# A change to a kernel

A Trainium2 kernel in Tile. Each change is traced through the code before it is run; then its result is given, and at the end why.

## The inputs

From the reference program:

~~~python
D_MODEL = 1024
BATCH = 1
SEQ = 512
DEPTH = 2
GRID_W = 64
CTX_LEN = 256
ROPE_BASE = 10000.0
LN_EPS = 1e-6
RMS_EPS = 1e-6
RET_HEADS = 4
RET_HEAD_DIM = 128
RET_WIDTH = RET_HEADS * RET_HEAD_DIM
RET_CHUNK = 128
MLA_HEADS = 4
MLA_Q_RANK = 384
MLA_KV_RANK = 256
MLA_NOPE = 128
MLA_ROPE = 64
MLA_V = 128
MLA_WIDTH = MLA_HEADS * MLA_V
ATTN_BLOCK = 128
LRU_WIDTH = 512
LRU_BLOCKS = 8
LRU_BLOCK = LRU_WIDTH // LRU_BLOCKS
LRU_C = 8.0
LRU_CONV = 4
SSD_HEADS = 8
SSD_HEAD_DIM = 64
SSD_WIDTH = SSD_HEADS * SSD_HEAD_DIM
SSD_GROUPS = 2
SSD_STATE = 128
SSD_CONV = 4
SSD_CHUNK = 128
SSD_XBC = SSD_WIDTH + 2 * SSD_GROUPS * SSD_STATE
N_BRANCH = 4
BRANCH_WIDTH = 512
D_FF = 2816
FFN_CONV = 3
DEEPNORM_ALPHA = (2 * DEPTH) ** 0.25
DEEPNORM_BETA = (8 * DEPTH) ** -0.25
IN_SPLITS = (N_BRANCH * D_MODEL, RET_WIDTH, RET_WIDTH, RET_WIDTH, RET_WIDTH, MLA_Q_RANK, MLA_KV_RANK, MLA_ROPE, LRU_WIDTH, LRU_WIDTH, SSD_WIDTH, SSD_XBC, 2 * SSD_HEADS)
IN_WIDTH = sum(IN_SPLITS)
~~~

The reference program's inputs, by name, type and shape:

~~~text
x: float32 [1, 512, 1024]
c: float32 [1, 1024]
ctx: float32 [1, 256, 1024]
c_ctx: float32 [1024]
ada_w: float32 [2, 1024, 6144]
ada_b: float32 [2, 6144]
w_in: float32 [2, 1024, 9424]
ret_decay: float32 [2, 2, 4]
ret_gn_w: float32 [2, 512]
ret_gn_b: float32 [2, 512]
mla_q_norm: float32 [2, 384]
mla_w_uq: float32 [2, 384, 768]
mla_kv_norm: float32 [2, 256]
mla_w_ukv: float32 [2, 256, 1024]
lru_conv_w: float32 [2, 4, 512]
lru_conv_b: float32 [2, 512]
lru_gate_w: float32 [2, 2, 2, 8, 64, 64]
lru_gate_b: float32 [2, 2, 2, 512]
lru_lambda: float32 [2, 2, 512]
ssd_conv_w: float32 [2, 4, 1024]
ssd_conv_b: float32 [2, 1024]
ssd_dt_bias: float32 [2, 2, 8]
ssd_a_log: float32 [2, 2, 8]
ssd_d: float32 [2, 8]
ssd_norm_w: float32 [2, 512]
w_branch: float32 [2, 4, 512, 1024]
w_out: float32 [2, 1024, 1024]
ln1_w: float32 [2, 1024]
ln1_b: float32 [2, 1024]
ffn_w_up: float32 [2, 1024, 5632]
ffn_conv_w: float32 [2, 3, 5632]
ffn_conv_b: float32 [2, 5632]
ffn_w_down: float32 [2, 2816, 1024]
ln2_w: float32 [2, 1024]
ln2_b: float32 [2, 1024]
~~~

## The kernel

This version passes the check below. Parts that the changes do not touch are left out, as marked.

~~~python
import numpy as np
import concourse.bass as bass
import concourse.tile as tile
from concourse import mybir
F32 = mybir.dt.float32
F32R = mybir.dt.float32r
AF = mybir.ActivationFunctionType
ALU = mybir.AluOpType
AX = mybir.AxisListType
PSUM = bass.MemoryType.PSUM
DRAM = bass.MemoryType.DRAM
P = 128
D = 1024
DEPTH = 2
SEQ = 512
CTX = 256
T = CTX + SEQ
NT = T // P
D_FF = 2816
NF = D_FF // P
LN_EPS = 1e-6
RMS_EPS = 1e-6
ALPHA = (2 * DEPTH) ** 0.25
RET_SCALE = 128 ** -0.5
MLA_SCALE = 192 ** -0.5
# ... lines 26 to 42 stand in the diff
_PO = {}
_n = 0
for _name, _w in (("gn_w", 4), ("gn_b", 4), ("qn", 3), ("kvn", 2), ("lcw", 16), ("lcb", 4), ("lgb", 16), ("lam", 8), ("scw", 32), ("scb", 8), ("snw", 4), ("fcw", 132), ("fcb", 44)):
    _PO[_name] = (_n, _w)
    _n += _w
NPV = _n
NPR = 48
TCOPT = dict(schedule_with_timeline_sim=False)
def MARK(nc, name):
    pass
def trunk(tc, xin, cc, const, pv, pr, rows, ada_b, ada_w, w_in, w_uq, w_ukv, w_lg, w_br, w_out, w_up, w_dn, out):
    nc = tc.nc
    uid = [0]
    def nm(p):
        uid[0] += 1
        return f"{p}{uid[0]}"
    from contextlib import ExitStack
    with ExitStack() as ctx:
        E = ctx.enter_context
        cp = E(tc.tile_pool(name="cp", bufs=1))
        lp = E(tc.tile_pool(name="lp", bufs=1))
        sm = E(tc.tile_pool(name="sm", bufs=4))
        tp = E(tc.tile_pool(name="tp", bufs=4))
        wp = E(tc.tile_pool(name="wp", bufs=3))
# ... lines 67 to 71 left out
        act, dve, pool, pe, sy = nc.scalar, nc.vector, nc.gpsimd, nc.tensor, nc.sync
        def S(dt=F32, w=T):
            return cur[-1].tile([P, w], dt, tag="q" if w == 512 and len(cur) == 2 else "s", name=nm("s"), **({"bufs": N_HALF} if w == 512 and len(cur) == 2 else {}))
        def G():
            return pg.tile([P, 512], F32, tag="g", name=nm("g"))
        def C():
            return pc.tile([P, 512], F32, tag="c", name=nm("c"))
# ... lines 79 to 85 stand in the diff
            if s2 is None:
                dve.tensor_scalar(out=o, in0=a, scalar1=s1, scalar2=None, op0=op0)
            else:
                dve.tensor_scalar(out=o, in0=a, scalar1=s1, scalar2=s2, op0=op0, op1=op1)
        def stt(o, a, s, b, op0, op1):
            dve.scalar_tensor_tensor(out=o, in0=a, scalar=s, in1=b, op0=op0, op1=op1)
        MUL, ADD, SUB, MAX, MIN = ALU.mult, ALU.add, ALU.subtract, ALU.max, ALU.min
        cst = cp.tile([P, NCONST], F32, name="cst")
        sy.dma_start(out=cst, in_=const)
        def K(name):
            o, w = _CO[name]
            return cst[:, o:o + w]
        ident = K("ident")
        cosr = K("cosr").rearrange("p (a o b) -> p a o b", a=4, o=1)
# ... lines 100 to 118 stand in the diff
            if shape is None:
                return hi, lo
            a, b = shape
            return (hi[:, 0:f].rearrange("p (a b) -> p a b", a=a), lo[:, 0:f].rearrange("p (a b) -> p a b", a=a))
        def split(src, hi, lo):
            act.copy(hi, src)
# ... lines 125 to 129 left out
        def fm(wh, wl, nk, x, segs):
            res = []
            for off, n in segs:
                ps = G()
                for k in range(nk):
                    xh, xl = x[k]
                    mm3(ps[:, 0:n], wh[:, k, :], wl[:, k, :], xh[:, off:off + n], xl[:, off:off + n], k == 0, k == nk - 1)
                res.append((ps, off, n))
            return res
        def tm(units, cols, x, pairs):
            ps = {p: G().rearrange("p (a b) -> p a b", a=2) for p in pairs}
            nk_all = sum(n for _, n in units)
            k = 0
            for (wh, wl), n in units:
                for kk in range(n):
                    xh, xl = x[k]
                    for p in pairs:
                        for a in range(2):
                            t0 = (2 * p + a) * P
                            o = ps[p][:, a, 0:cols]
                            sh, sl = xh[:, t0:t0 + P], xl[:, t0:t0 + P]
                            wkh, wkl = wh[:, kk, :], wl[:, kk, :]
                            first = k == 0 and a == 0
                            last = k == nk_all - 1 and a == 1
                            pe.matmul(o, lhsT=sh, rhs=wkh, start=first, stop=False, skip_group_check=True)
                            pe.matmul(o, lhsT=sl, rhs=wkh, start=False, stop=False, skip_group_check=True)
                            pe.matmul(o, lhsT=sh, rhs=wkl, start=False, stop=last, skip_group_check=True)
                    k += 1
            return ps
# ... lines 159 to 174 left out
        sy.dma_start(out=cct, in_=cc)
# ... lines 176 to 178 left out
        sc = cp.tile([P, 8, 4], F32R, name="sc")
        ts(cth, cth, 0.5, MUL)
        sc32 = cth.rearrange("p (a b) -> p a b", a=8)
        act.copy(sc[:, :, 0:2], sc32)
        tt(sc[:, :, 2:4], sc32, sc[:, :, 0:2].bitcast(F32), SUB)
        modc = [cp.tile([P, 4, 2, 8], F32, name=f"modc{l}") for l in range(DEPTH)]
# ... lines 185 to 200 stand in the diff
                    continue
                wh, wl = unit(ada_w[l, b, u], shape=(2, 512))
                for kk in range(2):
# ... lines 204 to 210 stand in the diff
            if vec in MODV:
                for j in range(4):
                    pe.matmul(p2[:, 2 * j:2 * j + 2], lhsT=r5[:, j * P:(j + 1) * P], rhs=sel[0:5, :], start=j == 0, stop=j == 3, skip_group_check=True)
                o = modc[l][:, MODV[vec], :, 4 * half:4 * half + 4]
                i = p2[:, 0:8].rearrange("p (j s) -> p s j", s=2)
                if vec in (1, 4):
                    ts(o, i, 1.0, ADD)
                else:
# ... lines 219 to 225 stand in the diff
            for b in blocks:
                ada_block(l, b)
                yield
        def drain(g, n=10 ** 9):
            for _ in range(n):
                if next(g, "end") == "end":
                    return
        def ln_stats(halves, eps=LN_EPS):
# ... lines 234 to 238 left out
            rs = small(2, "rs")
# ... lines 240 to 242 left out
        def to_hT(l, which, pair, xh, hT):
            strm = 1 if pair == 0 else 0
            t0 = 2 * pair * P
            mc = modc[l]
            for kp in range(4):
                ps = C().rearrange("p (k a b) -> p k a b", k=2, a=2)
                for k2 in range(2):
                    k = 2 * kp + k2
                    for a in range(2):
                        pe.transpose(ps[:, k2, a, :], xh[a][k // 4][:, (k % 4) * P:(k % 4 + 1) * P], ident)
                for k2 in range(2):
                    k = 2 * kp + k2
                    tmp = T256()
                    pk = ps[:, k2, :, :].rearrange("p a b -> p (a b)")
                    if k2:
                        ts(tmp, pk, mc[:, 2 * which + 1, strm, k:k + 1], MUL, mc[:, 2 * which, strm, k:k + 1], ADD)
                    else:
                        act.activation(out=tmp, in_=pk, func=AF.Identity, bias=mc[:, 2 * which, strm, k:k + 1], scale=mc[:, 2 * which + 1, strm, k:k + 1])
                    split(tmp, hT[k][0][:, t0:t0 + 256], hT[k][1][:, t0:t0 + 256])
        def new_hT():
            return [(hp.tile([P, T], F32R, tag="h", name=nm("hh")), hp.tile([P, T], F32R, tag="h", name=nm("hl"))) for _ in range(8)]
        def normalise(halves, dst, on_act=False):
# ... lines 265 to 273 left out
        def load_gate(l, which, s):
            bc = {}
# ... lines 276 to 278 left out
            return bc
        def load_bc(l, which):
            bc = load_gate(l, which, 0)
            for i, n in enumerate("wb"):
                for h in range(2):
                    t = S(w=512)
# ... lines 285 to 305 stand in the diff
                    tt(m[h], m[h], bc["w", h], MUL)
                    tt(m[h], m[h], bc["b", h], ADD)
                    sy.dma_start(out=dst[t][:, 512 * h:512 * (h + 1)], in_=m[h])
                if again:
                    x = [S(w=512), S(w=512)]
                    normalise(m, x, True)
                    xs.append(x)
            return xs
        def pair_of(t, p):
            with tc.high_priority(offset=100):
                hi, lo = T256(F32R, "v"), T256(F32R, "v")
                split(t[:, 2 * p * P:(2 * p + 2) * P], hi, lo)
            return [(hi[:, a * P:(a + 1) * P], lo[:, a * P:(a + 1) * P]) for a in range(2)]
        def tm_whole(w, nk, x, p):
# ... lines 320 to 327 stand in the diff
            return ps
        def tm_wide(units, nk, xsl):
            ps = [[G(), G()] for _ in range(2)]
            for k in range(nk):
                wh, wl = units(k)
                x = xsl(k)
                for a in range(2):
                    xh, xl = x[a]
                    for h in range(2):
                        cs = slice(512 * h, 512 * (h + 1))
# ... lines 338 to 341 left out
        def conv(ps, dst, wcol, bcol, taps):
            left = (taps - 1) // 2
            for p, off, n in ps:
                act.activation(out=dst[:, off:off + n], in_=p[:, 0:n], func=AF.Identity, bias=bcol, scale=wcol(left))
                for k in range(taps):
                    s = k - left
                    if s == 0:
                        continue
                    a, b = max(0, -s), n - max(0, s)
# ... lines 351 to 359 stand in the diff
                return v[:, o + a:o + (w if b is None else b)]
            q["V"] = V
# ... lines 362 to 364 left out
            u = small(16, "z")
# ... lines 366 to 421 stand in the diff
            qp = (1, 2, 0) if full else (1, 2)
            qq, kk, vv, gg = {}, {}, {}, {}
            def project(dst, h, pairs):
                us = [(unit(W(), shape=(4, 256)), 4) for _ in range(2)]
                ps = tm(us, 256, hT, pairs)
# ... lines 427 to 430 left out
            def gate(h):
                wh, wl = unit(W(), shape=(8, 128))
# ... lines 433 to 437 left out
            def core(h):
# ... lines 439 to 485 left out
                for c0, cn in ((2, 4),) + (((0, 2),) if full else ()):
# ... lines 487 to 515 left out
                    cs = slice(c0 * P, (c0 + cn) * P)
                    t = S(w=512)
                    act.activation(out=t[:, 0:cn * P], in_=yT[:, 0:cn * P], func=AF.Identity, bias=q["gn"][:, 4 + h:5 + h], scale=q["gn"][:, h:h + 1])
                    tt(gs[:, cs], gs[:, cs], t[:, 0:cn * P], MUL)
                    split(gs[:, cs], oT[0][:, cs], oT[1][:, cs])
                outs.append(oT)
            both = (1, 2, 0)
# ... lines 523 to 528 stand in the diff
            core(0)
# ... lines 530 to 539 left out
        def mla_proj(q, W, hT, full, lat, kr, dt):
# ... lines 541 to 583 left out
            for name, src, nk, ps_, vn in (("kv", b, 2, (1, 2, 0), "kvn"), ("q", a, 3, qp, "qn")):
                for k in range(nk):
                    hi, lo = S(F32R), S(F32R)
                    lat[name, k] = (hi, lo)
                    for grp in ((1, 2), (0,)):
                        if grp[0] not in ps_:
                            continue
                        ps = C()
                        for i, p in enumerate(grp):
                            for t in range(2):
                                j = 2 * i + t
                                pe.transpose(ps[:, j * P:(j + 1) * P], src[p][:, t, k * P:(k + 1) * P], ident)
                        n = 2 * len(grp) * P
# ... lines 597 to 626 stand in the diff
            segs = [SEG_L] + ([SEG_C] if full else [])
            ql = [lat["q", k] for k in range(3)]
            kl = [lat["kv", k] for k in range(2)]
            qn = []
            for u in range(2):
                wh, wl = unit(WQ(u), 768, shape=(6, 128))
                for j in range(2):
                    t = S()
                    for ps, off, n in fm(wh[:, 3 * j:3 * j + 3, :], wl[:, 3 * j:3 * j + 3, :], 3, ql, segs):
                        act.copy(t[:, off:off + n], ps[:, 0:n])
# ... lines 637 to 689 stand in the diff
                    for gi, t in enumerate(grp):
                        qs = slice(t * P, (t + 1) * P)
                        ksegs = [SEG_L, SEG_C] if t >= 2 else [SEG_C]
                        sps = []
                        mx = small(2, "mx")
# ... lines 695 to 701 stand in the diff
                            tt(mx[:, 0:1], mx[:, 0:1], mx[:, 1:2], MAX)
                        ts(mx[:, 0:1], mx[:, 0:1], -MLA_SCALE, MUL)
                        pr_ = S()
                        sums = small(2, "sums")
                        for i, (ps, off, n) in enumerate(sps):
                            act.activation(out=pr_[:, off:off + n], in_=ps[:, 0:n], func=AF.Exp, bias=mx[:, 0:1], scale=MLA_SCALE, accum_out=sums[:, i:i + 1])
# ... lines 708 to 731 left out
        def lru(q, W, WG, hT, full, outs):
# ... lines 733 to 735 left out
            gm = None
            for f in range(4):
                wh, wl = unit(W(), shape=(8, 128))
# ... lines 739 to 741 left out
                wh, wl = unit(W(), shape=(8, 128))
                gps = fm(wh, wl, 8, hT, ([SEG_C] if full else []) + [SEG_L])
                gg, t = S(), S()
                for p, off, n in gps:
                    act.copy(gg[:, off:off + n], p[:, 0:n])
                act.activation(out=t[:, osl], in_=gg[:, osl], func=AF.Square)
                ts(t[:, osl], t[:, osl], 0.044715, MUL, 1.0, ADD)
                tt(t[:, osl], t[:, osl], gg[:, osl], MUL)
                act.activation(out=t[:, osl], in_=t[:, osl], func=AF.Tanh, scale=GELU_C)
# ... lines 751 to 758 stand in the diff
                    t0, t1, a_, = S(), S(), S()
                    for g, dst in ((0, t0), (1, t1)):
                        i = 4 * (f % 2) + 2 * d + g
                        j = 8 * d + 4 * g + f
                        for off, n in (SEG_C, SEG_L):
                            z = C()
# ... lines 765 to 789 left out
        def ssd(q, W, hT, dt, full, outs):
# ... lines 791 to 797 left out
            tt(x3, dt, q["dtb"].rearrange("p (o x) -> p o x", o=1).to_broadcast([P, 6, 16]), ADD)
            exp_negabs(e, x, 96)
            log1p_of(lgp, e, 96)
            stt(dtt.rearrange("p c x o -> p (c x o)"), x, 0.0, lgp, MAX, ADD)
            dA3 = dA.rearrange("p (c x) -> p c x", c=6)
            tt(dA3, dt2, q["a"].to_broadcast([P, 6, 16]), MUL)
# ... lines 804 to 811 stand in the diff
            cdec = lp.tile([P, 6, 16, 1], F32, tag="cdec", name=nm("cdec"))
            wst = lp.tile([P, 6, 16, 1], F32, tag="wst", name=nm("wst"))
            eac = lp.tile([P, 6, 16, 1], F32, tag="eac", name=nm("eac"))
            w3 = wst.rearrange("p c x o -> p c (x o)")
            tt(w3, ps, ac, SUB)
            act.activation(out=cdec.rearrange("p c x o -> p c (x o)"), in_=ps, func=AF.Exp)
# ... lines 818 to 831 stand in the diff
                def xbc(i, segs):
                    wh, wl = unit(W(), shape=(8, 128))
                    ps = fm(wh, wl, 8, hT, segs)
                    u, t = S(), S()
                    conv(ps, u, lambda k: scw[:, 8 * k + i:8 * k + i + 1], scw[:, 32 + i:33 + i], 4)
                    sl = slice(segs[0][0], T)
# ... lines 838 to 867 left out
                for d, order in ((0, (0, 1, 2, 3, 4, 5)), (1, (1, 0, 5, 4, 3, 2))):
# ... lines 869 to 871 left out
                    for i, c in enumerate(order[:-1]):
# ... lines 873 to 880 left out
                        else:
                            src = sd[c // 3][:, c % 3, :]
# ... lines 883 to 887 left out
                for hl in range(4):
# ... lines 889 to 891 left out
                    gm = []
                    for d in range(2):
                        col = 8 * d + h
                        for s_ in range(2):
                            tt(xd[:, d, 3 * s_:3 * s_ + 3, :], xt[s_][:, :, hc], dtt[:, 3 * s_:3 * s_ + 3, col, :].to_broadcast([P, 3, 64]), MUL)
                        L = S()
# ... lines 898 to 906 stand in the diff
                        act.activation(out=L[:, sl], in_=L[:, sl], func=AF.Exp)
                        tt(L[:, sl], L[:, sl], cb[d].rearrange("p a b -> p (a b)")[:, sl], MUL)
                        gm.append(L3)
                    ps = C()[:, 0:384].rearrange("p (a b) -> p a b", a=6)
# ... lines 911 to 913 left out
                    for s_ in range(2):
                        c0 = max(3 * s_, qch[0])
# ... lines 916 to 993 left out
        def phase(n):
            cur[:] = [None] * (n - 1) + [None]
            cm = tc.tile_pool(name=nm("ph"), bufs=(N_SLOT, N_SLOT_FF)[n - 1], reuse_waits="tile")
# ... lines 997 to 999 left out
        res = [xin[t * P:(t + 1) * P, :] for t in range(NT)]
# ... lines 1001 to 1012 left out
        first = {p: first_pair(p) for p in (1, 2, 0)}
# ... lines 1014 to 1017 left out
        prep = layer_prep(0)
        from itertools import chain
        ada_rest = chain(ada_all(0, (4, 5, 8, 9, 6, 7, 10, 11)), ada_all(1, (2, 3, 0, 1, 4, 5, 8, 9, 6, 7, 10, 11)))
        for l in range(DEPTH):
# ... lines 1022 to 1044 left out
                        credit[0] = min(credit[0], 0.0)
            def queue(b, o, first=False, last=False):
                fill.append(merge(WGate(b), WBr(b), hT, o, acc, first, last, full))
            ro, mo, so, lo_, lat, kr = [], [], [], [], {}, []
            dt = lp.tile([P, 6, 16], F32, tag="dt", name=nm("dt"))
            MARK(nc, f"ret{l}")
            mp = mla_proj(prep, W, hT, full, lat, kr, dt)
            fill.append(mp)
            weave(retention(prep, W, hT, full, ro))
            if mp in fill:
                fill.remove(mp)
            queue(0, ro, first=True)
            MARK(nc, f"mlaproj{l}")
            credit[0] = 0.0
            weave(F_MLAP for _ in mp)
            MARK(nc, f"mlacore{l}")
            weave(mla_core(prep, lambda u: w_uq[l, u], lambda u: w_ukv[l, u], lat, kr, full, mo))
            queue(1, mo)
            MARK(nc, f"ssd{l}")
            weave(ssd(prep, W, hT, dt, full, so))
            queue(3, so)
            MARK(nc, f"lru{l}")
            weave(lru(prep, W, lambda u: w_lg[l, u], hT, full, lo_))
            queue(2, lo_, last=True)
            MARK(nc, f"rest{l}")
            weave(iter([1e9]))
            MARK(nc, f"wout{l}")
# ... lines 1072 to 1087 stand in the diff
            V = prep["V"]
            segs = [SEG_L] + ([SEG_C] if full else [])
            sv = [None] * NF
            def up(i, pieces):
                if sv[i] is None:
                    sv[i] = S()
# ... lines 1094 to 1101 stand in the diff
                            t = S(w=512)
                            act.activation(out=t[:, 0:n], in_=g[:, 0:n], func=AF.Tanh)
                            stt(g[:, 0:n], t[:, 0:n], 1.0, g[:, 0:n], ADD, MUL)
                            gs.append(g)
# ... lines 1106 to 1117 stand in the diff
            if full:
                hT = new_hT()
            for p in pairs:
                if p == 0:
                    bc.update(load_gate(l, 1, 1))
# ... lines 1123 to 1130 stand in the diff
            ph.__exit__(None, None, None)
# ... lines 1132 to 1138 stand in the diff
    def put(name, a):
        o, w = _CO[name]
        c[:a.shape[0], o:o + w] = a
    i = np.arange(P)
    put("ident", np.eye(P, dtype=f))
    for dim, cn, sn in ((128, "cosr", "sinr"), (64, "cosm", "sinm")):
# ... lines 1145 to 1151 left out
    put("posf", np.maximum(d, 0))
    put("posb", np.maximum(-d, 0))
    put("mu", d >= 0)
    put("ml", d <= 0)
# ... lines 1156 to 1161 stand in the diff
    a = {k: np.asarray(v) for k, v in inputs.items()}
    L = DEPTH
# ... lines 1164 to 1184 left out
        pvs.append(np.concatenate([col(g[n]) for n in ("ret_gn_w", "ret_gn_b", "mla_q_norm", "mla_kv_norm", "lru_conv_w", "lru_conv_b", "lru_gate_b", "lru_lambda", "ssd_conv_w", "ssd_conv_b", "ssd_norm_w")] + [col(fcw), col(g["ffn_conv_b"])], 1))
# ... lines 1186 to 1225 left out
        lg = np.zeros((4, 2, 2, P, P), np.float32)
# ... lines 1227 to 1229 left out
        lg = lg.reshape(2, 8, P, P).transpose(0, 2, 1, 3).reshape(2, P, 1024)
# ... lines 1231 to 1258 left out
~~~

## The check

Each version is built for the chip and then run in the instruction-level simulator with its race detector on. The run must end, and the outputs must be finite and agree with the reference within bounds. A version can fail by a data race, a semaphore race, a deadlock, NaN or inf, wrong values, a read of memory that it has not written, or a refusal by the build. The simulator fills memory that was never written with NaN and refuses most reads of bytes that still belong to an earlier tile. Tile gives a tile its slot at its first write; tiles of one tag take their slots in the order in which the code first writes them, while other ready work may be reordered; a deadlock over slots is found when the kernel is built. The race detector takes semaphore waits and drains, with what follows from them, as order. Queue order serves between TensorE's matmuls and transposes, except in the row-tile case below; on another engine it does not order a compute instruction's write after an earlier compute instruction's read, whatever the distance. It also counts as data races, when nothing orders them, two engines on one PSUM bank and 32-partition quadrant, reads included; two matmuls from different row tiles of one tiling mode into one bank and quadrant; and two Pool instructions in which different Q7 cores both read or both write the same 16 partitions, the cores being counted from each operand's start partition. A wait on an engine's compute instruction covers its earlier compute instructions. Most reads of SBUF or PSUM bytes last written under another tensor's name are refused, padding included.

## Change 1, to the kernel above

~~~diff
--- before.py
+++ after.py
@@ -26,17 +26,20 @@
 GELU_C = (2.0 / np.pi) ** 0.5
 SEG_C = (0, CTX)
 SEG_L = (CTX, SEQ)
-N_SLOT = 27
+N_T = 4
+N_O = 6
+N_WL = 7
+N_WH = 4
+N_SLOT = 26
 F_RET, F_MLAP, F_MLAU, F_MLAC = 16, 40, 40, 0
 F_SSD0, F_SSDS, F_SSDH, F_SSDI, F_LRU = 0, 10, 10, 10, 10
 N_SLOT_FF = 22
-N_HALF = 10
-N_UP = 3
-O_UP = 500
+N_HALF = 8
+N_EARLY = (6, 6)
 WHOLE = (2, 0)
 _CO = {}
 _n = 0
-for _name, _w in (("ident", 128), ("cosr", 256), ("sinr", 256), ("cosm", 128), ("sinm", 128), ("posf", 128), ("posb", 128), ("mu", 128), ("ml", 128), ("rowf", 128), ("rowb", 128), ("col", 2), ("sel", 2)):
+for _name, _w in (("ident", 128), ("cosr", 256), ("sinr", 256), ("cosm", 128), ("sinm", 128), ("posf", 128), ("posb", 128), ("mu", 128), ("ml", 128), ("rowf", 128), ("rowb", 128), ("col", 2), ("sel", 2), ("two", 16)):
     _CO[_name] = (_n, _w)
     _n += _w
 NCONST = _n
@@ -79,7 +82,9 @@
         def small(n, tag="sm", dt=F32):
             return sm.tile([P, n], dt, tag=tag, name=nm(tag))
         def T256(dt=F32, tag="t"):
-            return tp.tile([P, 256], dt, tag=tag, name=nm("t"), bufs=3 if tag == "t" else 4)
+            return tp.tile([P, 256], dt, tag=tag, name=nm("t"), bufs=N_T if tag == "t" else 4)
+        def O():
+            return tp.tile([P, 512], F32, tag="o", name=nm("o"), bufs=N_O)
         def tt(o, a, b, op):
             dve.tensor_tensor(out=o, in0=a, in1=b, op=op)
         def ts(o, a, s1, op0, s2=None, op1=None):
@@ -100,19 +105,22 @@
         sinr = K("sinr").rearrange("p (a o b) -> p a o b", a=4, o=1)
         cosm = K("cosm").rearrange("p (a o b) -> p a o b", a=4, o=1)
         sinm = K("sinm").rearrange("p (a o b) -> p a o b", a=4, o=1)
-        identr = cp.tile([16, 16], F32R, name="identr")
-        act.copy(identr, ident[0:16, 0:16])
+        two = cp.tile([48, 16], F32R, name="two")
+        act.copy(two, K("two")[0:48, :])
         nhalf = cp.tile([P, 16], F32, name="nhalf")
         dve.memset(nhalf, -0.5)
         def rpow(o, a):
             pool.tensor_tensor(out=o, in0=a, in1=nhalf[:, 0:a.shape[-1]], op=ALU.pow)
+        def whole(ap, f=1024):
+            t = wp.tile([P, 1024], F32R, tag="wl", name=nm("wl"), bufs=N_WL)
+            sy.dma_start(out=t.bitcast(F32)[:, 0:f], in_=ap[:, 0:f])
+            return t
         def unit(ap, f=1024, shape=None):
             with tc.high_priority(offset=100):
-                raw = wp.tile([P, 1024], F32, tag="wr", name=nm("wr"))
-                sy.dma_start(out=raw[:, 0:f], in_=ap[:, 0:f])
-                hi = wp.tile([P, 1024], F32R, tag="wh", name=nm("wh"))
+                lo = whole(ap, f)
+                raw = lo.bitcast(F32)
+                hi = wp.tile([P, 1024], F32R, tag="wh", name=nm("wh"), bufs=N_WH)
                 act.copy(hi[:, 0:f], raw[:, 0:f])
-                lo = wp.tile([P, 1024], F32R, tag="wl", name=nm("wl"))
                 for c in range(0, f, 512):
                     e = min(f, c + 512)
                     tt(lo[:, c:e], raw[:, c:e], hi[:, c:e].bitcast(F32), SUB)
@@ -185,16 +193,15 @@
         modr = [dp.tile([2, 2, 2, 512], F32, name=f"modr{l}") for l in range(DEPTH)]
         sel = K("sel")
         MODV = {0: 0, 1: 1, 3: 2, 4: 3}
-        def ada_block(l, b, whole=False):
-            r5 = sm.tile([5, 512], F32, tag="row", name=nm("r5"), bufs=2)
-            if whole:
+        def ada_block(l, b, unsplit=False):
+            r5 = O()[0:5, :]
+            if unsplit:
                 dve.memset(r5, 0.0)
             sy.dma_start(out=r5[4:5, :], in_=ada_b[l:l + 1, b * 512:(b + 1) * 512])
             ps = G()
             for u in range(4):
-                if whole:
-                    raw = wp.tile([P, 1024], F32, tag="wr", name=nm("wr"))
-                    sy.dma_start(out=raw, in_=ada_w[l, b, u])
+                if unsplit:
+                    raw = whole(ada_w[l, b, u]).bitcast(F32)
                     for kk in range(2):
                         k = 2 * u + kk
                         pe.matmul(ps[0:2, :], lhsT=sc32[:, k, :], rhs=raw[:, kk * 512:(kk + 1) * 512], start=k == 0, stop=k == 7)
@@ -204,7 +211,7 @@
                     k = 2 * u + kk
                     pe.matmul(ps[0:4, :], lhsT=sc[:, k, :], rhs=wh[:, kk, :], start=k == 0, stop=False)
                     pe.matmul(ps[0:4, :], lhsT=sc[:, k, :], rhs=wl[:, kk, :], start=False, stop=k == 7)
-            nr = 2 if whole else 4
+            nr = 2 if unsplit else 4
             act.copy(r5[0:nr, :], ps[0:nr, :])
             vec, half = b // 2, b % 2
             p2 = C()
@@ -219,7 +226,7 @@
                     dve.tensor_copy(o, i)
             else:
                 pe.matmul(p2[0:2, :], lhsT=sel[0:5, :], rhs=r5, start=True, stop=True)
-                g2 = sm.tile([2, 512], F32, tag="row", name=nm("g2"), bufs=2)
+                g2 = O()[0:2, :]
                 act.activation(out=g2, in_=p2[0:2, :], func=AF.Copy, scale=0.5 if vec == 2 else 1.0)
                 sy.dma_start(out=modr[l][0 if vec == 2 else 1, :, half, :], in_=g2)
         def ada_all(l, blocks):
@@ -285,21 +292,26 @@
                     sy.dma_start(out=t, in_=rows[l, 2 * which + i:2 * which + i + 1, 512 * h:512 * (h + 1)].to_broadcast([P, 512]))
                     bc[n, h] = t
             return bc
-        def post_norm(pair, ps, res, bc, dst, again):
+        def load_res(pair, res):
+            rs = {}
+            for a in range(2):
+                for h in range(2):
+                    r = rs[a, h] = S(w=512)
+                    sy.dma_start(out=r, in_=res[2 * pair + a][:, 512 * h:512 * (h + 1)])
+            return rs
+        def post_norm(pair, ps, rs, bc, dst, again):
             s = 1 if pair == 0 else 0
             o = {}
             with tc.high_priority(offset=600):
                 for a in range(2):
                     for h in range(2):
-                        o[a, h] = tp.tile([P, 512], F32, tag="o", name=nm("o"), bufs=6)
+                        o[a, h] = O()
                         tt(o[a, h], ps[a][h], bc["g", s, h], MUL)
             xs = []
             for a in range(2):
                 t = 2 * pair + a
                 for h in range(2):
-                    r = S(w=512)
-                    sy.dma_start(out=r, in_=res[t][:, 512 * h:512 * (h + 1)])
-                    stt(o[a, h], r, ALPHA, o[a, h], MUL, ADD)
+                    stt(o[a, h], rs[a, h], ALPHA, o[a, h], MUL, ADD)
                 m = [o[a, 0], o[a, 1]]
                 normalise(m, m, True)
                 for h in range(2):
@@ -320,8 +332,7 @@
             ps = [[G(), G()] for _ in range(2)]
             for k in range(nk):
                 with tc.high_priority(offset=100):
-                    raw = wp.tile([P, 1024], F32, tag="wr", name=nm("wr"))
-                    sy.dma_start(out=raw, in_=w(k))
+                    raw = whole(w(k)).bitcast(F32)
                 for a in range(2):
                     for h in range(2):
                         pe.matmul(ps[a][h], lhsT=x[k][:, (2 * p + a) * P:(2 * p + a + 1) * P], rhs=raw[:, 512 * h:512 * (h + 1)], start=k == 0, stop=k == nk - 1)
@@ -351,9 +362,9 @@
                     stt(dst[:, off + a:off + b], p[:, a + s:b + s], wcol(k), dst[:, off + a:off + b], MUL, ADD)
         def layer_prep(l):
             q = {}
-            v = lp.tile([P, NPV], F32, tag="pv", name=nm("pv"))
+            v = lp.tile([P, NPV], F32, tag=f"pv{l}", name=nm("pv"))
             sy.dma_start(out=v, in_=pv[l])
-            r = lp.tile([P, NPR], F32, tag="pr", name=nm("pr"))
+            r = lp.tile([P, NPR], F32, tag=f"pr{l}", name=nm("pr"))
             sy.dma_start(out=r, in_=pr[l:l + 1, :].to_broadcast([P, NPR]))
             def V(name, a=0, b=None):
                 o, w = _PO[name]
@@ -366,56 +377,39 @@
             exp_negabs(u, z, 16)
             lgp = small(16, "z")
             log1p_of(lgp, u, 16)
-            lg = lp.tile([P, 8], F32, tag="lgr", name=nm("lgr"))
+            lg = lp.tile([P, 8], F32, tag=f"lgr{l}", name=nm("lgr"))
             stt(lg, z[:, 0:8], 0.0, lgp[:, 0:8], MIN, SUB)
             spv = small(16, "z")
             ts(spv[:, 0:8], z[:, 8:16], -1.0, MUL, 0.0, MAX)
             tt(spv[:, 0:8], spv[:, 0:8], lgp[:, 8:16], ADD)
-            l4 = lp.tile([P, 16], F32, tag="l4", name=nm("l4"))
+            l4 = lp.tile([P, 16], F32, tag=f"l4{l}", name=nm("l4"))
             ts(l4[:, 0:8], spv[:, 0:8], -4.0, MUL)
             ts(l4[:, 8:16], spv[:, 0:8], 4.0, MUL)
             q["l4"] = l4
-            gb = lp.tile([P, 16], F32, tag="gb", name=nm("gb"))
+            gb = lp.tile([P, 16], F32, tag=f"gb{l}", name=nm("gb"))
             ts(gb, V("lgb"), 0.5, MUL)
             q["gb"] = gb
             q["lg"] = lg
-            gn = lp.tile([P, 8], F32, tag="gn", name=nm("gn"))
+            gn = lp.tile([P, 8], F32, tag=f"gn{l}", name=nm("gn"))
             o = _PO["gn_w"][0]
             ts(gn, v[:, o:o + 8], 0.5, MUL)
             q["gn"] = gn
-            scw = lp.tile([P, 40], F32, tag="scw", name=nm("scw"))
+            scw = lp.tile([P, 40], F32, tag=f"scw{l}", name=nm("scw"))
             o = _PO["scw"][0]
             ts(scw, v[:, o:o + 40], 0.5, MUL)
             q["scw"] = scw
-            fcg = lp.tile([P, 88], F32, tag="fcg", name=nm("fcg"))
+            fcg = lp.tile([P, 88], F32, tag=f"fcg{l}", name=nm("fcg"))
             ts(fcg[:, 0:66], V("fcw", 0, 66), 0.5, MUL)
             ts(fcg[:, 66:88], V("fcb", 0, 22), 0.5, MUL)
             q["fcg"] = fcg
             q["dtb"] = r[:, 8:24]
-            a = lp.tile([P, 1, 16], F32, tag="sa", name=nm("sa"))
+            a = lp.tile([P, 1, 16], F32, tag=f"sa{l}", name=nm("sa"))
             act.activation(out=a[:, 0, :], in_=r[:, 24:40], func=AF.Exp)
             ts(a[:, 0, :], a[:, 0, :], -1.0, MUL)
             q["a"] = a
             q["dskip"] = r[:, 40:48]
             return q
         def retention(q, W, hT, full, outs):
-            lg = q["lg"]
-            dm = S(w=512).rearrange("p (a b) -> p a b", a=4)
-            qd = [S(w=512).rearrange("p (a o b) -> p a o b", a=4, o=1) for _ in range(2)]
-            kd = lp.tile([P, 8], F32, tag="kd", name=nm("kd"))
-            cd = lp.tile([P, 8], F32, tag="cd", name=nm("cd"))
-            for h in range(4):
-                t = T256()
-                act.activation(out=t[:, 0:P], in_=K("posf"), func=AF.Exp, scale=lg[:, h:h + 1])
-                act.activation(out=t[:, P:256], in_=K("posb"), func=AF.Exp, scale=lg[:, 4 + h:5 + h])
-                stt(t[:, 0:P], t[:, 0:P], RET_SCALE, K("mu"), MUL, MUL)
-                stt(t[:, P:256], t[:, P:256], RET_SCALE, K("ml"), MUL, MUL)
-                tt(dm[:, h, :], t[:, 0:P], t[:, P:256], ADD)
-                for d, rn in ((0, "rowf"), (1, "rowb")):
-                    act.activation(out=qd[d][:, h, 0, :], in_=K(rn), func=AF.Exp, scale=lg[:, 4 * d + h:4 * d + h + 1])
-                    act.activation(out=kd[:, 4 * d + h:4 * d + h + 1], in_=K("col")[:, d:d + 1], func=AF.Exp, scale=lg[:, 4 * d + h:4 * d + h + 1])
-            ts(kd, kd, RET_SCALE, MUL)
-            act.activation(out=cd, in_=lg, func=AF.Exp, scale=128.0)
             toks = list(range(NT))
             qch = toks if full else toks[2:]
             V = q["V"]
@@ -523,6 +517,23 @@
             project(qq, 0, qp)
             gate(0)
             gate(1)
+            lg = q["lg"]
+            dm = S(w=512).rearrange("p (a b) -> p a b", a=4)
+            qd = [S(w=512).rearrange("p (a o b) -> p a o b", a=4, o=1) for _ in range(2)]
+            kd = lp.tile([P, 8], F32, tag="kd", name=nm("kd"))
+            cd = lp.tile([P, 8], F32, tag="cd", name=nm("cd"))
+            for h in range(4):
+                t = T256()
+                act.activation(out=t[:, 0:P], in_=K("posf"), func=AF.Exp, scale=lg[:, h:h + 1])
+                act.activation(out=t[:, P:256], in_=K("posb"), func=AF.Exp, scale=lg[:, 4 + h:5 + h])
+                stt(t[:, 0:P], t[:, 0:P], RET_SCALE, K("mu"), MUL, MUL)
+                stt(t[:, P:256], t[:, P:256], RET_SCALE, K("ml"), MUL, MUL)
+                tt(dm[:, h, :], t[:, 0:P], t[:, P:256], ADD)
+                for d, rn in ((0, "rowf"), (1, "rowb")):
+                    act.activation(out=qd[d][:, h, 0, :], in_=K(rn), func=AF.Exp, scale=lg[:, 4 * d + h:4 * d + h + 1])
+                    act.activation(out=kd[:, 4 * d + h:4 * d + h + 1], in_=K("col")[:, d:d + 1], func=AF.Exp, scale=lg[:, 4 * d + h:4 * d + h + 1])
+            ts(kd, kd, RET_SCALE, MUL)
+            act.activation(out=cd, in_=lg, func=AF.Exp, scale=128.0)
             project(kk, 0, both)
             project(vv, 0, both)
             yield 0
@@ -597,30 +608,28 @@
                         o = 2 * grp[0] * P
                         act.activation(out=hi[:, o:o + n], in_=ps[:, 0:n], func=AF.Copy, scale=V(vn, k, k + 1))
                         stt(lo[:, o:o + n], ps[:, 0:n], V(vn, k, k + 1), hi[:, o:o + n].bitcast(F32), MUL, SUB)
-            kA, kB = S(), S()
+            kh, kl = S(F32R), S(F32R)
             for p in (1, 2, 0):
-                z = S(w=512).rearrange("p (a b) -> p a b", a=2)
-                dve.memset(z, 0.0)
                 src = b[p][:, :, 256:320]
+                z = T256()
+                z4 = z.rearrange("p (a d b) -> p a d b", a=2, d=2)
                 if p:
-                    m = T256().rearrange("p (c a b) -> p c a b", c=4, a=2)
+                    m = T256().rearrange("p (c a o b) -> p c a o b", c=4, a=2, o=1)
                     cs, sn = cosm[:, 2 * p - 2:2 * p, 0, :], sinm[:, 2 * p - 2:2 * p, 0, :]
                     x1, x2 = src[:, :, 0:32], src[:, :, 32:64]
-                    tt(m[:, 0], x1, cs, MUL)
-                    tt(m[:, 1], x2, sn, MUL)
-                    tt(m[:, 2], x1, sn, MUL)
-                    tt(m[:, 3], x2, cs, MUL)
-                    tt(z[:, :, 64:96], m[:, 0], m[:, 1], SUB)
-                    tt(z[:, :, 96:128], m[:, 2], m[:, 3], ADD)
+                    for i, (x, y) in enumerate(((x1, cs), (x2, sn), (x1, sn), (x2, cs))):
+                        tt(m[:, i, :, 0, :], x, y, MUL)
+                    m = [m[:, i].to_broadcast([P, 2, 2, 32]) for i in range(4)]
+                    tt(z4[:, :, :, 0:32], m[0], m[1], SUB)
+                    tt(z4[:, :, :, 32:64], m[2], m[3], ADD)
                 else:
-                    dve.tensor_copy(z[:, :, 64:128], src)
+                    dve.tensor_copy(z4, src.rearrange("p a (o b) -> p a o b", o=1).to_broadcast([P, 2, 2, 64]))
                 ps = C()
                 for t in range(2):
-                    pe.transpose(ps[:, t * P:(t + 1) * P], z[:, t, 64:192], ident)
-                    pe.transpose(ps[:, (2 + t) * P:(3 + t) * P], z[:, t, 0:128], ident)
-                act.copy(kA[:, 2 * p * P:(2 * p + 2) * P], ps[:, 0:256])
-                act.copy(kB[:, 2 * p * P:(2 * p + 2) * P], ps[:, 256:512])
-            kr += [kA, kB]
+                    pe.transpose(ps[:, t * P:(t + 1) * P], z[:, t * P:(t + 1) * P], ident)
+                act.copy(kh[:, 2 * p * P:(2 * p + 2) * P], ps[:, 0:256])
+                tt(kl[:, 2 * p * P:(2 * p + 2) * P], ps[:, 0:256], kh[:, 2 * p * P:(2 * p + 2) * P].bitcast(F32), SUB)
+            kr += [kh, kl]
             yield 0
         def mla_core(q, WQ, WK, lat, kr, full, outs):
             qp = (1, 2, 0) if full else (1, 2)
@@ -637,53 +646,57 @@
                     qn.append(t)
             us = [(unit(WQ(2), 768, shape=(3, 256)), 3)]
             ps = tm(us, 256, ql, qp)
-            qr = [S(), S()]
+            qr = [S(F32R) for _ in range(4)]
             for p in qp:
-                x = S(w=512).rearrange("p (a h b) -> p a h b", a=2, h=4)
-                pv_ = ps[p].rearrange("p a (h b) -> p a h b", h=4)
+                x = [S(w=512) for _ in range(2)]
+                x4 = [t.rearrange("p (h d b) -> p h d b", h=4, d=2) for t in x]
+                pv_ = ps[p].rearrange("p a (h o b) -> p a h o b", h=4, o=1)
                 if p:
                     cs = cosm[:, 2 * p - 2:2 * p, :, :].to_broadcast([P, 2, 4, 32])
                     sn = sinm[:, 2 * p - 2:2 * p, :, :].to_broadcast([P, 2, 4, 32])
-                    x1, x2 = pv_[:, :, :, 0:32], pv_[:, :, :, 32:64]
-                    m = T256().rearrange("p (a h b) -> p a h b", a=2, h=4)
-                    m2 = T256().rearrange("p (a h b) -> p a h b", a=2, h=4)
-                    tt(m, x1, cs, MUL)
-                    tt(m2, x2, sn, MUL)
-                    tt(x[:, :, :, 0:32], m, m2, SUB)
-                    m3 = T256().rearrange("p (a h b) -> p a h b", a=2, h=4)
-                    m4 = T256().rearrange("p (a h b) -> p a h b", a=2, h=4)
-                    tt(m3, x1, sn, MUL)
-                    tt(m4, x2, cs, MUL)
-                    tt(x[:, :, :, 32:64], m3, m4, ADD)
+                    x1, x2 = pv_[:, :, :, 0, 0:32], pv_[:, :, :, 0, 32:64]
+                    m = [T256().rearrange("p (a h o b) -> p a h o b", a=2, h=4, o=1) for _ in range(4)]
+                    for t, (xx, y) in zip(m, ((x1, cs), (x2, sn), (x1, sn), (x2, cs))):
+                        tt(t[:, :, :, 0, :], xx, y, MUL)
+                    for t in range(2):
+                        mt = [i[:, t].to_broadcast([P, 4, 2, 32]) for i in m]
+                        tt(x4[t][:, :, :, 0:32], mt[0], mt[1], SUB)
+                        tt(x4[t][:, :, :, 32:64], mt[2], mt[3], ADD)
                 else:
-                    act.copy(x, pv_)
-                xf = x.rearrange("p a h b -> p a (h b)")
-                ps2 = C()
+                    for t in range(2):
+                        act.copy(x4[t], pv_[:, t].to_broadcast([P, 4, 2, 64]))
+                ts_ = slice(2 * p * P, (2 * p + 2) * P)
                 for hp_ in range(2):
-                    for t in range(2):
-                        pe.transpose(ps2[:, (2 * hp_ + t) * P:(2 * hp_ + t + 1) * P], xf[:, t, hp_ * P:(hp_ + 1) * P], ident)
-                for hp_ in range(2):
-                    act.copy(qr[hp_][:, 2 * p * P:(2 * p + 2) * P], ps2[:, hp_ * 256:(hp_ + 1) * 256])
+                    ps2 = C()
+                    for j in range(2):
+                        for t in range(2):
+                            h = 2 * hp_ + j
+                            pe.transpose(ps2[:, (2 * j + t) * P:(2 * j + t + 1) * P], x[t][:, h * P:(h + 1) * P], ident)
+                    for j in range(2):
+                        h = 2 * hp_ + j
+                        act.copy(qr[h][:, ts_], ps2[:, j * 256:(j + 1) * 256])
+                        tt(qr[h][64:P, ts_], ps2[64:P, j * 256:(j + 1) * 256], qr[h][64:P, ts_].bitcast(F32), SUB)
+            yield 1e9
             wkh, wkl = unit(WK(0), shape=(8, 128))
             wvh, wvl = unit(WK(1), shape=(2, 512))
-            vps = {}
             vt = [None] * 4
             kn = [None] * 4
-            for h in range(4):
-                kn[h] = S()
-                for ps, off, n in fm(wkh[:, 2 * h:2 * h + 2, :], wkl[:, 2 * h:2 * h + 2, :], 2, kl, [SEG_L, SEG_C]):
-                    act.copy(kn[h][:, off:off + n], ps[:, 0:n])
-                if h % 2 == 0:
-                    cs = slice(256 * (h // 2), 256 * (h // 2) + 256)
-                    vps = tm([((wvh[:, :, cs], wvl[:, :, cs]), 2)], 256, kl, (1, 2, 0))
-                    for j in range(2):
-                        vt[h + j] = S().rearrange("p (a b) -> p a b", a=6)
-                        for p in range(3):
-                            act.copy(vt[h + j][:, 2 * p:2 * p + 2, :], vps[p][:, :, j * P:(j + 1) * P])
+            def keys(hp_):
+                for h in (2 * hp_, 2 * hp_ + 1):
+                    kn[h] = S()
+                    for ps, off, n in fm(wkh[:, 2 * h:2 * h + 2, :], wkl[:, 2 * h:2 * h + 2, :], 2, kl, [SEG_L, SEG_C]):
+                        act.copy(kn[h][:, off:off + n], ps[:, 0:n])
+                cs = slice(256 * hp_, 256 * hp_ + 256)
+                vps = tm([((wvh[:, :, cs], wvl[:, :, cs]), 2)], 256, kl, (1, 2, 0))
+                for j in range(2):
+                    vt[2 * hp_ + j] = S().rearrange("p (a b) -> p a b", a=6)
+                    for p in range(3):
+                        act.copy(vt[2 * hp_ + j][:, 2 * p:2 * p + 2, :], vps[p][:, :, j * P:(j + 1) * P])
+            keys(0)
             yield F_MLAU
             for h in range(4):
-                k_r = kr[h % 2]
-                q_r = qr[h // 2]
+                if h == 1:
+                    keys(1)
                 oT = (S(F32R), S(F32R))
                 for grp in ((2, 3, 4, 5),) + (((0, 1),) if full else ()):
                     ops = C()
@@ -695,7 +708,8 @@
                         for i, (off, n) in enumerate(ksegs):
                             ps = G()
                             pe.matmul(ps[:, 0:n], lhsT=qn[h][:, qs], rhs=kn[h][:, off:off + n], start=True, stop=False)
-                            pe.matmul(ps[:, 0:n], lhsT=q_r[:, qs], rhs=k_r[:, off:off + n], start=False, stop=True)
+                            pe.matmul(ps[:, 0:n], lhsT=qr[h][:, qs], rhs=kr[0][:, off:off + n], start=False, stop=False)
+                            pe.matmul(ps[:, 0:n], lhsT=qr[h][:, qs], rhs=kr[1][:, off:off + n], start=False, stop=True)
                             dve.tensor_reduce(out=mx[:, i:i + 1], in_=ps[:, 0:n], axis=AX.X, op=MAX)
                             sps.append((ps, off, n))
                         if len(ksegs) == 2:
@@ -751,8 +765,7 @@
                 stt(gg[:, osl], t[:, osl], 1.0, gg[:, osl], ADD, MUL)
                 yield 0
                 if f % 2 == 0:
-                    gm = wp.tile([P, 1024], F32, tag="wr", name=nm("wg"))
-                    sy.dma_start(out=gm, in_=WG(f // 2))
+                    gm = whole(WG(f // 2)).bitcast(F32)
                 g4 = gm.rearrange("p (a b) -> p a b", a=8)
                 hh = []
                 for d in range(2):
@@ -804,8 +817,11 @@
             ps = C()[:, 0:96].rearrange("p (c x) -> p c x", c=6)
             pe.matmul(ps[:, :, 0:8], lhsT=K("mu"), rhs=dA3[:, :, 0:8], start=True, stop=True)
             pe.matmul(ps[:, :, 8:16], lhsT=K("ml"), rhs=dA3[:, :, 8:16], start=True, stop=True)
-            ac = lp.tile([P, 6, 16], F32, tag="ac", name=nm("ac"))
+            ac2 = lp.tile([P, 6, 48], F32, tag="ac", name=nm("ac"))
+            ac = ac2[:, :, 0:16]
+            dve.memset(ac2[:, :, 16:32], 0.0)
             dve.tensor_copy(ac, ps)
+            dve.tensor_copy(ac2[:, :, 32:48], ps)
             ps = C()[:, 0:96].rearrange("p (c x) -> p c x", c=6)
             pe.matmul(ps[:, :, 0:8], lhsT=ident[:, P - 1:P].to_broadcast([P, P]), rhs=ac[:, :, 0:8], start=True, stop=True)
             pe.matmul(ps[:, :, 8:16], lhsT=ident[:, 0:1].to_broadcast([P, P]), rhs=ac[:, :, 8:16], start=True, stop=True)
@@ -818,14 +834,14 @@
             act.activation(out=w3, in_=w3, func=AF.Exp)
             act.activation(out=eac.rearrange("p c x o -> p c (x o)"), in_=ac, func=AF.Exp)
             tt(w3, w3, dt2, MUL)
-            acT = (S(F32R)[0:16, :], S(F32R)[0:16, :])
+            acT = S(F32R)[0:48, :]
             for c0, cn in ((0, 3), (3, 3)):
                 ps = C()
                 for c in range(cn):
-                    pe.transpose(ps[0:16, c * P:(c + 1) * P], ac[:, c0 + c, :], ident)
+                    pe.transpose(ps[0:48, c * P:(c + 1) * P], ac2[:, c0 + c, :], ident)
                 cs = slice(c0 * P, (c0 + cn) * P)
-                act.copy(acT[0][:, cs], ps[0:16, 0:cn * P])
-                tt(acT[1][:, cs], ps[0:16, 0:cn * P], acT[0][:, cs].bitcast(F32), SUB)
+                act.copy(acT[:, cs], ps[0:48, 0:cn * P])
+                tt(acT[32:48, cs], ps[32:48, 0:cn * P], acT[32:48, cs].bitcast(F32), SUB)
             scw = q["scw"]
             ys = []
             for g in range(2):
@@ -898,9 +914,7 @@
                         L3 = L.rearrange("p (a b) -> p a b", a=6)
                         for off, n in [SEG_L] + ([SEG_C] if full else []):
                             ps = C()
-                            lt = identr[:, col:col + 1].to_broadcast([16, P])
-                            pe.matmul(ps[:, 0:n], lhsT=lt, rhs=acT[0][:, off:off + n], start=True, stop=False)
-                            pe.matmul(ps[:, 0:n], lhsT=lt, rhs=acT[1][:, off:off + n], start=False, stop=True)
+                            pe.matmul(ps[:, 0:n], lhsT=two[:, col:col + 1].to_broadcast([48, P]), rhs=acT[:, off:off + n], start=True, stop=True)
                             for c in range(off // P, (off + n) // P):
                                 ts(L3[:, c, :], ps[:, c * P - off:(c + 1) * P - off], ac[:, c, col:col + 1], SUB, 0.0, MIN)
                         sl = slice(qch[0] * P, T)
@@ -1072,16 +1086,33 @@
             bc = load_bc(l, 0)
             hT2 = new_hT()
             mid = [None] * NT
+            early = {}
+            def up_part(u, ps, o, off, n, first):
+                wh, wl = unit(w_up[l, u], shape=(8, 128))
+                for k in range(8):
+                    xh, xl = (x[:, off:off + n] for x in hT2[k])
+                    d = ps[:, o:o + n]
+                    pe.matmul(d, lhsT=wh[:, k, :], rhs=xh, start=first and k == 0, stop=False, skip_group_check=True)
+                    pe.matmul(d, lhsT=wh[:, k, :], rhs=xl, start=False, stop=False, skip_group_check=True)
+                    pe.matmul(d, lhsT=wl[:, k, :], rhs=xh, start=False, stop=k == 7, skip_group_check=True)
+            def begin_up():
+                for u in range(N_EARLY[l]):
+                    ps = early[u] = G() if u < 4 else C()
+                    up_part(u, ps, 0, CTX, SEQ if full else 256, True)
             for p in pairs:
                 if p == 0:
                     bc.update(load_gate(l, 0, 1))
                 for a in range(2):
                     mid[2 * p + a] = dp.tile([P, D], F32, name=nm("mid"))
+                rs = load_res(p, res)
                 if p in WHOLE:
                     ps = tm_whole(lambda k: w_out[l, k], 8, acc, p)
                 else:
                     ps = tm_wide(lambda k: unit(w_out[l, k]), 8, lambda k: pair_of(acc[k], p))
-                to_hT(l, 1, p, post_norm(p, ps, res, bc, mid, True), hT2)
+                xs = post_norm(p, ps, rs, bc, mid, True)
+                if p == pairs[-1]:
+                    begin_up()
+                to_hT(l, 1, p, xs, hT2)
             MARK(nc, f"up{l}")
             ph.__exit__(None, None, None)
             ph = phase(2)
@@ -1094,8 +1125,16 @@
                 v = sv[i]
                 gs = []
                 for j in range(2):
-                    wh, wl = unit(w_up[l, 2 * i + j], shape=(8, 128))
-                    for p, off, n in fm(wh, wl, 8, hT2, pieces):
+                    u = 2 * i + j
+                    if u in early:
+                        ps = early.pop(u)
+                        if not full:
+                            up_part(u, ps, 256, CTX + 256, 256, False)
+                        res = [(ps, CTX, SEQ)]
+                    else:
+                        wh, wl = unit(w_up[l, u], shape=(8, 128))
+                        res = fm(wh, wl, 8, hT2, pieces)
+                    for p, off, n in res:
                         if j == 0:
                             g = S(w=512)
                             conv([(p, 0, n)], g, lambda k: prep["fcg"][:, 22 * k + i:22 * k + i + 1], prep["fcg"][:, 66 + i:67 + i], 3)
@@ -1106,12 +1145,13 @@
                         else:
                             conv([(p, off, n)], v, lambda k: V("fcw", 66 + 22 * k + i, 67 + 22 * k + i), V("fcb", 22 + i, 23 + i), 3)
                             tt(v[:, off:off + n], gs.pop(0)[:, 0:n], v[:, off:off + n], MUL)
-            n_up = N_UP if full else 0
-            with tc.high_priority(offset=O_UP):
-                for i in range(n_up):
-                    up(i, [SEG_L])
-            for i in range(NF):
+            n_up = N_EARLY[l] // 2
+            for i in range(n_up):
+                up(i, None)
+            for i in range(0 if full else n_up, NF):
                 up(i, [SEG_C] if i < n_up else segs)
+            if full:
+                nprep = layer_prep(l + 1)
             MARK(nc, f"down{l}")
             bc = load_bc(l, 1)
             new = [None] * NT
@@ -1123,8 +1163,9 @@
                 for a in range(2):
                     t = 2 * p + a
                     new[t] = dp.tile([P, D], F32, name=nm("new")) if full else out[(t - 2) * P:(t - 1) * P, :]
+                rs = load_res(p, mid)
                 ps = tm_wide(lambda k: unit(w_dn[l, k]), NF, lambda k: pair_of(sv[k], p))
-                xs = post_norm(p, ps, mid, bc, new, full)
+                xs = post_norm(p, ps, rs, bc, new, full)
                 if full:
                     to_hT(l + 1, 0, p, xs, hT)
             res = new
@@ -1132,7 +1173,7 @@
             MARK(nc, "prep")
             if full:
                 ph = phase(1)
-                prep = layer_prep(l + 1)
+                prep = nprep
 def _tables():
     f = np.float32
     c = np.zeros((P, NCONST), f)
@@ -1156,6 +1197,7 @@
     put("rowf", np.repeat((i + 1)[None, :], P, 0))
     put("rowb", np.repeat((P - i)[None, :], P, 0))
     put("col", np.stack([P - 1 - i, i], 1))
+    put("two", np.tile(np.eye(32, 16, dtype=f), (2, 1))[0:48])
     put("sel", np.array([[1, 0], [0, 1], [1, 0], [0, 1], [1, 1]], f))
     return c
 def _pack(inputs):
~~~

### Trace

1. Hunks in order.
- Constants: `N_SLOT` 27→26, `N_HALF` 10→8; new `N_T`, `N_O`, `N_WL`, `N_WH`, `N_EARLY`, and a "two" column group of 16.
- `T256`/`O()`: tag "t" goes 3→4 slots; tag "o" is shared with `r5` and `g2`.
- `two` replaces `identr`; `whole`/`unit`: tag "wr" goes, "wl" has 7 slots and "wh" 4.
- `ada_block`: `r5` and `g2` come from `O()`.
- `load_res`/`post_norm`: four residual tiles are loaded ahead.
- `layer_prep`: tags per layer in `lp`. `retention`: tables move after the gates.
- `mla_proj`/`mla_core`: `kh`, `kl`, four `qr`, `yield 1e9`, `keys(0)` and `keys(1)`.
- `lru`: `gm` from "wl". `ssd`: `ac2`, `acT` on 48 partitions.
- Layer tail: `begin_up`, `up_part`, `early`, `nprep`.

2. `unit`: the DMA writes `t.bitcast(F32)`, `act.copy(hi, raw)` reads it, then `tt(lo[:, c:e], raw[:, c:e], hi..., SUB)` overwrites it. Is the in-place write safe? Input and output coincide element for element within one tensor. The subtraction reads `hi`, so it waits for the scalar copy that was the other reader. With f = 768 the pieces are 0:512 and 512:768, all loaded. This closes.

3. `r5`: unsplit, `memset` covers five rows, then row 4 and rows 0:2 are written. Split, rows 0:4 come from `act.copy` and row 4 by DMA. Every row of `sel[0:5, :]` meets written data.

4. `two`: `np.tile(np.eye(32, 16), (2, 1))[0:48]` has ones at (c, c) and (32+c, c), with rows 16 to 31 zero. `ac2` is written in columns 0:16, 16:32 (zero) and 32:48, so the transpose fills 48 partitions. `acT[32:48]` becomes ps minus its rounding. One matmul with K = 48 adds high and low parts. Starts at partition 32 agree on both inputs.

5. MLA rope values. `z4` holds each rotated key twice, so `kh` has 64 rows repeated and `kl` the remainder. `qr[h]` has the rounded query in rows 0:64 and the remainder in 64:128, written by `tt(qr[h][64:P, ts_], ps2[64:P, ...])`. The products with `kh` and `kl` give hi·hi + lo·hi + hi·lo + lo·lo. T256 sizes: 2·2·64 = 256 and 4·2·32 = 256. Four "t" tiles live at once equal `N_T` = 4. The values are right.

6. `begin_up`. When full, with the context pair last (its order is on unprinted lines), it reads columns 256:768, which belong to pairs 1 and 2 already put in `hT2`. When not full it reads 256:512, pair 1. The second half uses `up_part(u, ps, 256, CTX + 256, 256, False)` without a start: the Trainium skill's PSUM page says the first start cleared the bits of the whole 2 KiB bank, so columns 256:512 overwrite first and then add. Four G and two C tiles are held; `up(0)` to `up(2)` pop all six. This is correct.

7. Tag "q" in phase 2, `N_HALF` = 8. `bc` holds g, w, b = 6, leaving 2; `load_res` wants 4. Does this lock? The first two enter; `stt(o[a, h], rs[a, h], ...)` for a = 0 needs no further "q" tile and frees them; the next two enter and are freed likewise. Then x for a = 0 takes 2. Tight, but it likely advances.

8. Space, in bytes, phase 2: "s" 22·3072 = 67584; "q" 8·2048 = 16384; wp 11·4096 = 45056; tp 4096+4096+12288 = 20480; `cst` 1684·4 = 6736; per-layer prep 2·2068 = 4136; `ac2` 1152; cdec, wst, eac 1152; dt 384; kd and cd 64. With at least 16 "h" tiles (49152) the sum is 212276, before `dtt`, `cp`'s small tiles and `sm`. The stated room is about 208 KiB = 212992. The small `cp` tiles (sc, modc, two, nhalf) add some 770, so the sum sits at or just over the limit. The exact reserve is not printed, so a refusal for space is possible rather than proved.

9. Tag "s" in phase 1, now 26 slots. Where does `acc` live? It is eight [128, 768] fp32 operands (`w_out[l, k]` for 8 k, `lhsT=x[k][...]`), 24576 bytes. Step 8's sum leaves no room for them outside existing slots, and the 16 "h" tiles are `hT`, still read by ssd and lru. So eight "s" slots are inferred; the creating lines are left out. Before the merge the eight high and low tiles of `ro` would probably hold a like number.

10. Was the old code consistent with that? Old: kl 4, kr 2, qn 4, qr 2, acc 8 = 20. Then kn0, vt0, vt1, kn1, kn2, vt2, vt3 make 27, exactly `N_SLOT`. kn3's first write is a copy after the last projections of `kl` into PSUM; by then the four `kl` slots can be freed. So it fitted.

11. New count. After `qr` the `lat["q"]` tiles are free, since `tm(us, 256, ql, qp)` has read them. `yield 1e9` appears meant to let waiting merges run, so acc is live. Held: kl 4, kr 2, qn 4, qr 4, acc 8 = 22. `keys(0)` adds kn0, kn1, vt0, vt1 = 26, all slots.

12. Head 0 then reaches `pr_ = S()`, first written by the `Exp` activation: the 27th tile. Which of the 26 can go first? `qr`, `kr` and `qn` serve later heads. kn0 and vt0 serve head 0 itself, kn1 and vt1 head 1. acc waits for later merges and `w_out`. `kl` is last read in `keys(1)`, issued only under `if h == 1:`.

13. Could `keys(1)` run ahead and free `kl`? It needs fm for h = 2 and 3 (four G tiles) and tm (three G tiles), seven in all. At most eight PSUM banks are shared with C, and `begin_up` uses at least two C tiles, so seven G tiles at once are implausible. To recycle a G tile, `act.copy(kn[h]...)` must first write kn2, an "s" tile that comes after `pr_` in code order. `pr_` waits for `kl`, `kl` for `keys(1)`, and `keys(1)` for a slot behind `pr_`. That is a cycle. The old placement had all of `keys` ahead of any `pr_`.

14. Remaining places. `nprep` is built before the layer's last readers finish, but its `lp` tags are per layer, so those tiles do not wait for the old ones' slots. `gm` holds one of seven "wl" slots. `wkh` and `wvh` hold two of four "wh" slots over `yield F_MLAU`; what merge holds is not printed. `res` inside `up` is local, so the outer list survives.

15. Weighing: arithmetic, PSUM flags and written bytes hold. The strongest fault is the slot cycle in `mla_core`, met when layer 0 is built if acc takes eight slots, as the space sum suggests. A space refusal is the second candidate. The forecast is a deadlock over slots, with doubt because the lines creating acc are left out.

Verdict before the run: it deadlocks (chance of passing: 36 in 100).

### Result

The version was refused by the build.

~~~text
ValueError: Not enough space for pool "ph1831" with 82 kb per partition, max_allocated=0 in MemoryType.SB. There was 78.5 kb per partition left
  Pool allocated at kernel.py:1011
  line 1298, in kernel: trunk(tc, *args)
  line 63, in trunk: with ExitStack() as ctx:
~~~

## Trying a fix

Step 8 named this space limit. "ph1831" is the phase 2 pool: 22·3072 + 8·2048 = 83968 bytes, the message's 82 kb; 78.5 kb remain, so 3.5 kb are missing. `N_WL = 7` with `N_WH = 4` makes `wp` 8 kb larger; one "wl" slot returns 4 kb.

~~~diff
--- before.py
+++ after.py
@@ -29,5 +29,5 @@
 N_T = 4
 N_O = 6
-N_WL = 7
+N_WL = 6
 N_WH = 4
 N_SLOT = 26
~~~

The patch leaves 82.5 kb for the 82 kb pool, and phase 1 needs only 78 kb. Four "wh" slots pair with at most four live "wl" remainders, so six "wl" slots still leave two for `gm` and a whole load. "s" and "q" keep their counts, since `sv` fills 22 slots. The main risk is a slot deadlock in `mla_core`, as steps 12 and 13 describe, which the space refusal may have hidden. Chance of passing: 70 in 100.

The patched version was refused by the build.

~~~text
DOES NOT COMPILE: [INTERNAL_ERROR] [NCC_INLA001] Unhandled exception with message: === BIR verification failed ===
Reason: Instruction output is consumed by FP32r matmult I-537 but is not rounded to FP32r
Instruction: I-521
Opcode: DMACopy
Instruction Source: (DMACopy: I-521)Source Kernel "kernel:"File "kernel.py",line 116
Output index: 0
Argument AP:
Access Pattern: [[1024,128],[1,1024]]
Offset: 0
Memory Location: {wl127_520}@SB<0,62944>(128x4096)#Internal DebugInfo: <wl127_520||[128, 1024]>
[cut]
~~~

### A second try, on top of the first

The run shows the first fault gone: the pools fit and the build reached its verifier, so a second fault that it hid now shows. The message says that `DMACopy` I-521 writes all 1024 columns of `wl127_520` unrounded, and that FP32r matmult I-537 consumes that location. Line 116 is the load in `whole`. The change gave that load and the remainder `lo` one F32R tile: `unit` loads it whole, then rewrites it in place by 512-column `SUB` pieces. The verifier likely does not count those pieces as replacing the load, although step 2 is right about the values. A repair has to keep loads out of FP32r tiles. `whole` also feeds `ada_block`, `tm_whole` and `gm`, so an F32 tag there serves all four. Two "wr", four "wl" and four "wh" slots keep the present ten.

~~~diff
--- before.py
+++ after.py
@@ -29,5 +29,6 @@
 N_T = 4
 N_O = 6
-N_WL = 6
+N_WR = 2
+N_WL = 4
 N_WH = 4
 N_SLOT = 26
@@ -113,13 +114,13 @@
             pool.tensor_tensor(out=o, in0=a, in1=nhalf[:, 0:a.shape[-1]], op=ALU.pow)
         def whole(ap, f=1024):
-            t = wp.tile([P, 1024], F32R, tag="wl", name=nm("wl"), bufs=N_WL)
-            sy.dma_start(out=t.bitcast(F32)[:, 0:f], in_=ap[:, 0:f])
+            t = wp.tile([P, 1024], F32, tag="wr", name=nm("wr"), bufs=N_WR)
+            sy.dma_start(out=t[:, 0:f], in_=ap[:, 0:f])
             return t
         def unit(ap, f=1024, shape=None):
             with tc.high_priority(offset=100):
-                lo = whole(ap, f)
-                raw = lo.bitcast(F32)
+                raw = whole(ap, f)
                 hi = wp.tile([P, 1024], F32R, tag="wh", name=nm("wh"), bufs=N_WH)
                 act.copy(hi[:, 0:f], raw[:, 0:f])
+                lo = wp.tile([P, 1024], F32R, tag="wl", name=nm("wl"), bufs=N_WL)
                 for c in range(0, f, 512):
                     e = min(f, c + 512)
@@ -202,5 +203,5 @@
             for u in range(4):
                 if unsplit:
-                    raw = whole(ada_w[l, b, u]).bitcast(F32)
+                    raw = whole(ada_w[l, b, u])
                     for kk in range(2):
                         k = 2 * u + kk
@@ -333,5 +334,5 @@
             for k in range(nk):
                 with tc.high_priority(offset=100):
-                    raw = whole(w(k)).bitcast(F32)
+                    raw = whole(w(k))
                 for a in range(2):
                     for h in range(2):
@@ -766,5 +767,5 @@
                 yield 0
                 if f % 2 == 0:
-                    gm = whole(WG(f // 2)).bitcast(F32)
+                    gm = whole(WG(f // 2))
                 g4 = gm.rearrange("p (a b) -> p a b", a=8)
                 hh = []
~~~

Every FP32r weight operand now lies in a tile written only by the scalar copy or the `SUB`, while DMA data stays in F32 tiles. Ten slots of 4096 bytes keep the space total. Each `lo` pairs with one `hi`, so four "wl" slots match "wh". `gm` can hold one "wr" slot, and the other is freed by each unit's own split. A wrong value or race that the two refusals hid remains the risk. Chance of passing: 82 in 100.

The patched version passed the check.

The run confirms both patches: the pools fit, and with loads in F32 tiles the build ends and the check passes; nothing was run on a chip. Together the patches cure both faults. The second leaves the values as they were, which step 2 had right, and meets a rule of the build. Together they give up the in-place remainder and one of eleven weight slots. That the verifier ignored the two `SUB` pieces stays an inference. So the words "has to" in the second try go too far: no run shows whether another repair, such as one `SUB` over the whole loaded width, would also be accepted. The slot deadlock that the first forecast feared did not occur at 26 slots.

## Why change 1 failed

The deciding rule for space is that a pool must fit in what the open pools leave. Against the earlier passing kernel the pools beside phase 2 grew: `wp` by 8192 bytes, "t" by 1024, the per-layer tags by 2068, `ac2` by 768 and the constants by 64, while the "row" tag gave back 4096, in all +8020. Lowering `N_HALF` from 10 to 8 returned only 4096, so phase 2 was worse off by 3924 bytes. That kernel had the room.

The second fault has its own rule, which the verifier's message states for this `DMACopy`: here a weight load into a tile that an FP32r matmult reads must be rounded to FP32r by the instruction that outputs it. A DMA of raw fp32 written through an F32 view, as in `whole`, does not round. Before the change the raw weights had F32 tiles under "wr", and of the weight tiles only `hi` and `lo`, written by the scalar copy and the subtraction, were FP32r operands.

On a chip. The build refuses this version, so no program exists and nothing reaches a chip.

The trace in hindsight. Step 8 reached the first fault and stopped: "a refusal for space is possible rather than proved". Its items add up to 212280, not 212276, and sc, modc, two and nhalf add 768. That makes 213048 bytes, just above the figure of about 208 KiB, before `cth`, `cct`, `dtt` and the `sm` tags. Every item still missing could only raise the sum.

Step 2 asked only whether the in-place write keeps the values, and closed there. It did not ask whether the build accepts a DMA load in a tile that an FP32r matmul reads.

Steps 9 to 13 built a slot cycle on an inferred eight "s" slots for `acc`, and step 15 wrongly called it the strongest fault. The patched version keeps `N_SLOT = 26` and `keys(1)` as they were, and it builds. So the cycle that step 13 states is not there. Either the count of held slots in step 12 or the account in step 13 of what can run early is wrong, and the printed lines do not settle which.

To carry over. When a change retunes slot counts and splits or merges pool tags, add up each phase's bytes with all the pools open beside it, and take the difference from the passing kernel. A partial sum already over the limit is a refusal, since unlisted tiles only add. When a merge puts a raw load in an FP32r tile, check also who writes what the matmul reads, not the final values alone.
